# A change to a kernel

A Trainium2 kernel in raw Bass. Each change is traced through the code before it is run; then its result is given, and at the end why.

## The inputs

From the reference program:

~~~python
D_MODEL = 1024
BATCH = 1
SEQ = 256
DEPTH = 2
DEC_BATCH = 8
DEC_SEQ = 8
PAST_LEN = 1024
PAGE_SIZE = 128
HEAD_DIM = 64
ATTN_W = D_MODEL // 2
N_Q_HEADS = ATTN_W // HEAD_DIM
N_KV_HEADS = N_Q_HEADS // 4
Q_GROUP = N_Q_HEADS // N_KV_HEADS
KV_W = N_KV_HEADS * HEAD_DIM
WINDOW = 128
BLOCK = 128
ROT_DIM = HEAD_DIM // 4
ROPE_THETA = 500000.0
SSM_W = D_MODEL - ATTN_W
SSM_GROUP_CH = 16
N_SSM_GROUPS = SSM_W // SSM_GROUP_CH
SSM_STATE = 64
DT_MIN = 1e-3
DT_MAX = 1e-1
MIX_W = ATTN_W + SSM_W
IN_W = ATTN_W + 2 * KV_W + ATTN_W + 2 * SSM_W
SPLIT_IDX = (ATTN_W, ATTN_W + KV_W, ATTN_W + 2 * KV_W, 2 * ATTN_W + 2 * KV_W,
             2 * ATTN_W + 2 * KV_W + SSM_W)
EPS = 1e-6
NEG_INF = -1e30
kernel_name = "hymba_swa_sink_s5_adaln_step"
~~~

The reference program's inputs, by name, type and shape:

~~~text
x_prompt: float32 [1, 256, 1024]
x_sample: float32 [8, 8, 1024]
cache_k: float32 [2, 8, 128, 2, 64]
cache_v: float32 [2, 8, 128, 2, 64]
state_ssm_re: float32 [2, 8, 32, 64]
state_ssm_im: float32 [2, 8, 32, 64]
c_prompt: float32 [1, 1024]
c_sample: float32 [8, 1024]
norm_g: float32 [2, 1024]
w_ada: float32 [2, 1024, 3072]
b_ada: float32 [2, 3072]
w_in: float32 [2, 1024, 2304]
attn_sinks: float32 [2, 8]
ssm_a_re: float32 [2, 32, 64]
ssm_a_im: float32 [2, 32, 64]
ssm_log_dt: float32 [2, 32]
ssm_b_re: float32 [2, 32, 64, 16]
ssm_b_im: float32 [2, 32, 64, 16]
ssm_c_re: float32 [2, 32, 16, 64]
ssm_c_im: float32 [2, 32, 16, 64]
ssm_d: float32 [2, 32, 16]
w_glu: float32 [2, 512, 512]
b_glu: float32 [2, 512]
w_out: float32 [2, 1024, 1024]
final_g: float32 [1024]
~~~

## The kernel

This version passes the check below. Parts that the changes do not touch are left out, as marked.

~~~python
from contextlib import ExitStack
import numpy as np
import concourse.bass as bass
from concourse import mybir
from concourse.alu_op_type import AluOpType as ALU
F32 = mybir.dt.float32
F32R = mybir.dt.float32r
ACT = mybir.ActivationFunctionType
AX = mybir.AxisListType
P = 128
D = 1024
KT = D // P
DEPTH = 2
SEQ = 256
# ... lines 15 to 17 left out
TOK = SEQ + NS
J = TOK // T
JP = SEQ // T
PAD = 16
NPAIR = 2 * J + PAD
HD = 64
NQ = 4
KV = 2
WIN = 128
COL_K, COL_V, COL_ZA, COL_U, COL_ZS = 512, 640, 768, 1280, 1792
NI = 16
GC = 16
NST = 64
G = 2 * NI
MT = 4
# ... lines 33 to 35 left out
CT = 1 + NB
# ... lines 37 to 53 left out
AROW = 32
# ... lines 55 to 58 left out
QUADS = ((("q1", 1, 0), ("za0", 1, 1), ("za2", 0, 4), ("zs0", 1, 2), ("zs3", 0, 5), ("out3", 1, 3)),
         (("za2", 1, 4), ("zs3", 1, 5)))
QUAD_LOADS = ({"q1": 0, "za2": 1, "zs0": 2, "zs3": 3, "glu1": 4, "out5": 5}, {"za0": 0, "glu1": 1})
EARLY = (["ss0", "ss1", "u0", "u1"], ["u2", "u3", "u0", "u1"])
EARLY_AT = "out3"
CACHES_AT = "q1"
SKEW_AT = (["zs1"] * T,
           ["za1", "za1", "za2", "za2", "za3", "za3", "zs0", "zs0"])
GATES_AT = (8, 12)
HL = 2
def chunk_units(x):
    return [f"ss{4 * x + n}" if x < 4 else f"gate{4 * x - 16 + n}" for n in range(4)]
# ... lines 71 to 77 left out
PROJ_LAYER = ([f"u{m}" for m in range(4)] + [f"q{m}" for m in range(4)] + ["k", "v"]
              + [f"za{m}" for m in range(4)] + [f"zs{m}" for m in range(4)]
              + [f"glu{m}" for m in range(4)] + [f"out{m}" for m in range(8)])
LAST_PROJ_JOBS = ["yT4", "yT5"]
LAST_JOBS = ["yT0", "yT1", "yT2", "rmsF", "yT3"]
# ... lines 83 to 89 stand in the diff
def work_jobs():
# ... lines 91 to 101 stand in the diff
        jobs += [(l, x) for x in (("kcT0", "kcT1", "rope3", "rope4", "vT", "K0") if l == 0 else
                                  ("kcT0", "kcT1", "K0", "rope3", "rope4", "vT"))]
        if ahead:
            jobs.append((l + 1, "at1"))
        jobs += [(l, x) for x in ("ktok", "sc00", "sc01", *[f"y{n}" for n in range(4)],
                                  "sc10", "sc11", "sc12", "sc13", "ss0", "ss1", "at4", "state")]
        if ahead:
            jobs.append((l + 1, "at2"))
        jobs += [(l, x) for x in ("PT0", "PT1", "PT2", "PT3", "at5", "PT4", "PT5", "PTc", "PTn", "pv0", "pv1", "pvs")]
        if ahead:
            jobs.append((l + 1, "at3"))
    return jobs + [(DEPTH, job) for job in LAST_JOBS]
def constants():
# ... lines 115 to 121 left out
    for kv in range(KV):
# ... lines 123 to 141 left out
class Ring:
    def __init__(self, banks, filled, emptied, jobs):
        self.banks, self.n = banks, len(banks)
        self._filled, self._emptied = filled, emptied
        self.place = {job: q for q, job in enumerate(jobs)}
# ... lines 147 to 149 left out
    def bank(self, l, job):
        return self.banks[self._at(l, job)[0]]
# ... lines 152 to 154 left out
    def ready(self, l, job):
        b, k = self._at(l, job)
        return self._filled[b], k + 1
    def taken(self, l, job):
        b, k = self._at(l, job)
        return self._emptied[b], k + 1
    def filled(self, l, job):
        return self._filled[self._at(l, job)[0]]
    def emptied(self, l, job):
        return self._emptied[self._at(l, job)[0]]
class Steps:
    def __init__(self, eng, sem):
        self.eng, self.sem, self.n = eng, sem, 0
    def add(self, ins):
        self.n += 1
        ins.then_inc(self.sem, 1)
    def wait(self):
        self.eng.wait_ge(self.sem, self.n)
    def restart(self):
        if self.n:
            self.wait()
# ... lines 176 to 197 left out
def build(nc, a, out):
    ctx = ExitStack()
    with ctx:
        def sb(name, shape, dt=F32):
            return ctx.enter_context(nc.sbuf_tensor(name, shape, dt))
        def sem(name):
            return ctx.enter_context(nc.semaphore(name))
# ... lines 205 to 238 left out
        WB = R2[:, :].rearrange("p (n r i q) -> p n r i q", n=4, r=2, i=4)
# ... lines 240 to 244 left out
        h0 = R3[:, 1024:1024 + 2 * P].rearrange("p (r q) -> p r q", r=2)
# ... lines 246 to 268 left out
        stage = hn[:, :, :].rearrange("p a b -> p (a b)")[:, 0:4 * P].rearrange("p (n q) -> p n q", n=4)
        ga = sb("ga", [P, MT, TOK])
        gs = sb("gs", [P, MT, TOK])
# ... lines 272 to 278 left out
        epsb = sb("epsb", [P, 1])
        warm = sb("warm", [P, 1])
        sm = sb("sm", [P, 3, 5, 8])
# ... lines 282 to 334 left out
        kv_stored, state_stored, cache_copied, y_stored = (sem(n) for n in
                                                            ("kv_stored", "state_stored", "cache_copied", "y_stored"))
# ... lines 337 to 339 left out
        work = Ring(banks[3:8], [sem(f"work_filled{b}") for b in range(5)],
                    [sem(f"work_emptied{b}") for b in range(5)], work_jobs())
        def normed_at(l, k):
            return (norm_done, l * (KT - 1) + k + 1) if k < KT - 1 else work.taken(l, "rb")
# ... lines 344 to 349 stand in the diff
        ssm_exp = sem("ssm_exp")
        ssm_val = sem("ssm_val")
        ssm_ready = sem("ssm_ready")
        x_ready = sem("x_ready")
# ... lines 354 to 363 left out
        max_ready, p_exp, p_ready = sem("max_ready"), sem("p_exp"), sem("p_ready")
# ... lines 365 to 371 left out
        def _(sp):
# ... lines 373 to 375 left out
            def load(l, unit):
# ... lines 377 to 382 left out
                if kind in ("ss", "gate"):
                    sp.dma_start(dst.rearrange("p (k c) -> p k c", k=2), ada_rows(l, kind, m)).then_inc(landed, 16)
                elif kind in ("q", "za"):
                    for kv in reversed(range(KV)):
                        c0 = (0 if kind == "q" else COL_ZA) + kv * NQ * HD + m * HD
                        src = a["w_in"][l, :, c0:c0 + HD].rearrange("(k p) c -> p k c", p=P)
                        sp.dma_start(tiles[:, :, kv * HD:(kv + 1) * HD], src).then_inc(landed, 16)
# ... lines 390 to 393 left out
                elif kind == "glu":
                    src = a["w_glu"][l, :, m * 2 * P:(m + 1) * 2 * P].rearrange("(k p) c -> p k c", p=P)
                    sp.dma_start(dst.rearrange("p (k c) -> p k c", k=MT), src).then_inc(landed, 16)
                else:
                    for kv in range(KV):
                        r0 = kv * NQ * HD
                        src = a["w_out"][l, r0:r0 + NQ * HD, m * P:(m + 1) * P].rearrange("(k p) c -> p k c", p=HD)
                        sp.dma_start(tiles[kv * HD:(kv + 1) * HD, 0:MT, :], src).then_inc(landed, 16)
                    src = a["w_out"][l, MT * P:, m * P:(m + 1) * P].rearrange("(k p) c -> p k c", p=P)
                    sp.dma_start(tiles[:, MT:KT, :], src).then_inc(landed, 16)
            def caches(l):
                own = slice(l, l + 1)
# ... lines 406 to 408 left out
                for r, name in enumerate(("state_ssm_re", "state_ssm_im")):
                    src = a[name][own].rearrange("o b (i h) p -> (o b i) (h p)", h=2)
                    sp.dma_start(h0[:, r, :], src).then_inc(h0_in, 16)
# ... lines 412 to 415 left out
            def skew(l, s):
                if s == 0:
                    sp.wait_ge(zeros_set, 4)
                    sp.wait_ge(*work.taken(l, "K0"))
# ... lines 420 to 438 left out
            def y_turns(l):
                for n in range(4):
                    sp.wait_ge(*work.taken(l, f"y{n}"))
                for t in range(1, T, 2):
                    sp.dma_start(y_dram[:, :, t, :].rearrange("g c j -> c g j"), Ysb[t * GC:(t + 1) * GC])\
                        .then_inc(y_out, 16)
                sp.wait_ge(y_out, (l + 1) * 128)
                sp.wait_ge(skew_in, (l + 1) * 2 * T * 16)
# ... lines 447 to 452 stand in the diff
                    .then_inc(vcache_in, 16)
            sp.dma_start(crow[0:1, :], a["c_prompt"]).then_inc(cond_in, 16)
            sp.dma_start(crow[1:CT, :], a["c_sample"]).then_inc(cond_in, 16)
            for name, r0, r1 in (("norm_g", R_G, R_BADA), ("b_ada", R_BADA, R_BGLU), ("b_glu", R_BGLU, R_D)):
# ... lines 457 to 475 left out
            load(0, "u1")
# ... lines 477 to 488 left out
            for own, unit in UNITS[14:]:
# ... lines 490 to 496 left out
                if unit == "k":
                    u_turns(l)
                if unit in QUAD_LOADS[l]:
                    load_quad(l, QUAD_LOADS[l][unit])
# ... lines 501 to 512 stand in the diff
                return nc.tensor.matmul(out_, lhsT, rhs, start=start, stop=stop, skip_group_check=free)
            pe.wait_ge(const_in, 16)
            pe.wait_ge(silu_r, 1)
            b = work.bank(0, "cT")
            for k in range(KT):
# ... lines 518 to 535 left out
            def turn_inputs_B():
                pe.wait_ge(b_in, 16 * 2)
                for n in range(2):
                    b = proj.bank(0, f"BT{n}")
                    for c in range(8):
                        src = Braw[:, n * 8 + c:2048:GC]
                        ins = nc.tensor.transpose(b[:, c * 64:(c + 1) * 64], src, ident[0:64, 0:64])
# ... lines 543 to 552 left out
            def turn_sinks():
# ... lines 554 to 556 left out
                mm(b[:, 0:DEPTH * KV], sel, sinkc, True, True).then_inc(sinks_turned, 1)
            def sum_squares(l, job, layers):
# ... lines 559 to 562 left out
                for rows, tile, t0 in ((slice(0, P), 0, 0), (slice(0, P), 1, P), (slice(0, NS), 2, SEQ),
                                       (slice(NS, P), 2, SEQ)):
                    o, toks = work.bank(l, job)[rows, tile:tile + 1], slice(t0, t0 + rows.stop - rows.start)
# ... lines 566 to 568 left out
            def spread_root(l):
                pe.wait_ge(rstd_done, l + 1)
                pe.wait_ge(*work.room(l, "rb"))
                for tile, rows in enumerate((P, P, NS)):
                    ins = mm(work.bank(l, "rb")[:, tile * P:tile * P + rows],
                             rstd[0:rows, 0, tile:tile + 1].to_broadcast([rows, P]), ident[0:rows, 0:rows], True, True)
                ins.then_inc(work.filled(l, "rb"), 1)
            def modulation(l, unit):
# ... lines 577 to 581 left out
                src = place(l, unit)
# ... lines 583 to 588 left out
            def turn_modulation(l, x):
                pe.wait_ge(*ada.taken(l, f"am{x}"))
# ... lines 591 to 613 left out
            def project_two(l, jobs, tiles):
                first = tiles[0] == 0
                for job, k in [(job, k) for k in tiles for job in jobs] if first else \
# ... lines 617 to 620 left out
                    if first or job == jobs[0]:
                        pe.wait_ge(h_ready, l * KT + k + 1)
                    ins = split_passes(proj.bank(l, job)[:, 0:TOK], job, k, slice(k * P, (k + 1) * P), k,
# ... lines 624 to 626 left out
            def rope(l, n):
# ... lines 628 to 631 left out
                pe.wait_ge(*proj.taken(l, f"q{n}" if n < 4 else "k"))
                mm(work.bank(l, job)[:, 0:TOK], rot, qraw[:, n % 2, :], True, True).then_inc(work.filled(l, job), 1)
            def turn_B(l, n):
                job, r, q = f"WB{n}", n % 2, n // 2
                pe.wait_ge(*work.room(l, job))
                pe.wait_ge(wb_ready, l * 8 + n + 1)
                b = work.bank(l, job)
                for i in range(4):
                    ins = nc.tensor.transpose(b[:, i * P:(i + 1) * P], WB[:, q, r, i, :], ident)
                ins.then_inc(work.filled(l, job), 1)
            def values(l):
                pe.wait_ge(*proj.taken(l, "v"))
# ... lines 644 to 648 left out
            for l in range(DEPTH):
                if l == 0:
                    pe.wait_ge(*work.taken(0, "cT"))
                    for m in range(4):
                        modulation(0, f"ss{m}")
                    sum_squares(0, "rms", 1)
# ... lines 655 to 663 left out
                    project_two(0, ("u0", "u1"), range(4))
                    for m in range(12, 16):
                        modulation(0, f"ss{m}")
                        if m == 13:
                            turn_modulation(0, 2)
                    turn_modulation(0, 3)
                    project_two(0, ("u0", "u1"), range(4, KT))
# ... lines 671 to 679 stand in the diff
                    turn_B(l, n)
                for m in range(2, 4):
                    project(l, f"u{m}")
                for n in TURNED_AFTER[l].get("u3", ()):
                    turn_B(l, n)
                for m in range(4):
# ... lines 686 to 689 left out
                    for n in TURNED_AFTER[l].get(f"q{m}", ()):
                        turn_B(l, n)
                    if m == 2:
                        pe.wait_ge(h0_in, l * 32 + 32)
                        pe.wait_ge(*work.room(l, "h0"))
                        for r in range(2):
                            ins = nc.tensor.transpose(work.bank(l, "h0")[:, r * P:(r + 1) * P], h0[:, r, :], ident)
                        ins.then_inc(work.filled(l, "h0"), 1)
# ... lines 698 to 700 left out
                for n in range(8):
                    job, r, q = f"S{n}", n % 2, n // 2
                    pe.wait_ge(*work.room(l, job))
                    pe.wait_ge(*work.taken(l, f"WB{n}"))
                    for i in range(4):
                        g = 2 * (4 * q + i)
                        ins = mm(work.bank(l, job)[:, i * NPAIR:(i + 1) * NPAIR], WB[:, q, r, i, :],
# ... lines 708 to 742 left out
                pe.wait_ge(*work.taken(l, "rope4"))
# ... lines 744 to 794 left out
                for kv in range(KV):
# ... lines 796 to 798 left out
                    pe.wait_ge(*work.taken(l, "kcT0"))
                    pe.wait_ge(*work.taken(l, "kcT1"))
# ... lines 801 to 810 left out
                pe.wait_ge(*work.room(l, "state"))
# ... lines 812 to 818 left out
                ins.then_inc(work.filled(l, "state"), 1)
                pe.wait_ge(*work.taken(l, "vT"))
# ... lines 821 to 825 left out
                def turn_probabilities(tiles):
                    for n in tiles:
# ... lines 828 to 830 left out
                        for i in range(NQ):
                            src = P0[:, kv, i, :] if n < 2 else P1[:, kv, i, (n // 2 - 1) * P:(n // 2) * P]
# ... lines 833 to 861 left out
                for job, parts in (("pv0", ((0, 0),)), ("pv1", ((1, 0), (2, 1)))):
                    pe.wait_ge(*work.room(l, job))
                    for n, _ in parts:
                        for kv in range(KV):
                            pe.wait_ge(*work.taken(l, f"PT{2 * n + kv}"))
# ... lines 867 to 872 left out
                pe.wait_ge(*work.taken(l, "PTc"))
                pe.wait_ge(*work.taken(l, "PTn"))
# ... lines 875 to 919 left out
        def _(act):
# ... lines 921 to 927 left out
            def first_rows(tiles):
                for k in tiles:
                    act.wait_ge(*work.ready(0, f"xT{k}"))
                    fn(xT[:, k, :], work.bank(0, f"xT{k}")[:, 0:TOK], ACT.Copy).then_inc(work.emptied(0, f"xT{k}"), 1)
                    act.wait_ge(*work.taken(0, f"xT{k}"))
# ... lines 933 to 935 left out
            def inputs_B():
                for n in range(2):
                    act.wait_ge(*proj.ready(0, f"BT{n}"))
                    src = proj.bank(0, f"BT{n}")[:, :].rearrange("p (c w) -> p w c", c=8)
                    for r in range(2):
                        dst = Bsb[:, :, r, :, n * 8:(n + 1) * 8]
                        ins = fn(dst, src[:, r * W:(r + 1) * W, :].rearrange("p (l i) c -> p l i c", l=DEPTH), ACT.Copy)
                        if r == 1:
                            ins.then_inc(proj.emptied(0, f"BT{n}"), 1)
                        else:
                            step.add(ins)
            def inputs_C():
                for n in range(4):
                    l, r = n // 2, n % 2
                    act.wait_ge(*work.ready(0, f"CT{n}"))
                    for h in range(2):
                        rows = slice(h * NST, (h + 1) * NST)
                        src = work.bank(0, f"CT{n}")[rows, :].rearrange("p (i h c) -> p i h c", h=2, c=GC)[:, :, h, :]
                        ins = fn(Csb[rows, l, r], src, ACT.Copy, scale=(-1.0 if r else 1.0))
                        if h == 1:
                            ins.then_inc(work.emptied(0, f"CT{n}"), 1)
                        else:
                            step.add(ins)
                step.wait()
# ... lines 960 to 965 left out
            fn(zz[:, 3, :], rowsT[:, P + 2 * W:P + 3 * W], ACT.Exp).then_inc(ssm_val, 1)
            act.wait_ge(ssm_exp, 2)
            fn(zz[:, 6, :], zz[:, 4, :], ACT.Exp).then_inc(ssm_val, 1)
            def hi_part(l, n):
                unit = DENSE[n]
                act.wait_ge(loaded_of(l, unit), loads_at(l, unit))
                if n >= HL or l:
                    before, old = (l, DENSE[n - HL]) if n >= HL else (l - 1, DENSE[n - HL])
                    if old.startswith("glu"):
                        act.wait_ge(*proj.ready(before, f"glu{2 * int(old[3:]) + 1}"))
                    else:
                        act.wait_ge(*proj.ready(before, old))
                fn(w_hi[:, n % HL, :], place(l, unit), ACT.Copy).then_inc(hi_done, 1)
            def root(l, job):
                act.wait_ge(*work.ready(l, job))
                fn(rstd[:, 0, 0:3], work.bank(l, job)[:, 0:3], ACT.Sqrt, bias=epsb[:, 0:1]).then_inc(rstd_raw, 1)
            act.wait_ge(mean_set, 3)
            def modulation_rows(l, x):
                unit = f"ss{4 * x + 3}" if x < 4 else f"gate{4 * x - 13}"
# ... lines 985 to 988 left out
                    act.wait_ge(*work.ready(before, f"at{job[2:]}"))
                fn(arow_of(l, x), ada.bank(l, f"am{x}")[:, :], ACT.Copy).then_inc(ada.emptied(l, f"am{x}"), 1)
            def fetch_table():
                step.add(fn(warm[:, 0:1], epsb[:, 0:1], ACT.Sqrt))
# ... lines 993 to 998 stand in the diff
                    ssm_sines()
                    modulation_rows(0, 1)
# ... lines 1001 to 1018 stand in the diff
                        if k >= 2:
                            act.wait_ge(h_ready, l * KT + k - 1)
                        fn(hf[:, k % 2, 0:SEQ], xn(k)[:, 0:SEQ], ACT.Identity,
                           scale=mod[:, KT + k, 0:1], bias=mod[:, k, 0:1]).then_inc(hp_done, 1)
                    for k in (pair, pair + 1):
                        act.wait_ge(hs_done, l * KT + k + 1)
                        act.wait_ge(hp_done, l * KT + k + 1)
                        fn(h_hi[:, k, :], hf[:, k % 2, :], ACT.Copy).then_inc(hhi_done, 1)
                for m in range(4):
                    act.wait_ge(*proj.ready(l, f"u{m}"))
                    fn(u_sb[:, m], proj.bank(l, f"u{m}")[:, 0:TOK].rearrange("p (j t) -> p t j", t=T), ACT.Copy)\
                        .then_inc(proj.emptied(l, f"u{m}"), 1)
                    hi_part(l, m + 2)
                    act.wait_ge(*proj.taken(l, f"u{m}"))
                    act.dma_start(u_dram[m * 8:(m + 1) * 8].rearrange("g c t j -> (g c) (t j)"),
                                  u_sb[:, m].rearrange("p t j -> p (t j)")).then_inc(u_out, 16)
                    if (l, m) == (0, 1):
# ... lines 1036 to 1038 left out
                        for h in range(2):
                            rows = slice(h * NST, (h + 1) * NST)
                            fn(Bblk[rows, :, :, h, :], Bbar[rows], ACT.Copy).then_inc(blocks_set, 1)
                    for n in TURNED_AFTER[l].get(f"u{m}", ()):
                        turned_B(n)
                def raw_rows(n, job):
                    act.wait_ge(*proj.ready(l, job))
                    if n >= 2:
                        act.wait_ge(*work.taken(l, f"rope{n - 2}"))
                    fn(qraw[:, n % 2, :], proj.bank(l, job)[:, 0:TOK], ACT.Copy).then_inc(proj.emptied(l, job), 1)
                for m in range(4):
# ... lines 1050 to 1052 left out
                    hi_part(l, 6 + m)
                    for n in TURNED_AFTER[l].get(f"q{m}", ()):
                        turned_B(n)
# ... lines 1056 to 1060 left out
                for n in range(8):
                    job, r, q = f"S{n}", n % 2, n // 2
                    act.wait_ge(*work.ready(l, job))
                    for h in range(2):
                        rows = slice(h * NST, (h + 1) * NST)
                        src = work.bank(l, job)[rows, 0:4 * NPAIR].rearrange(
                            "p (i x) -> p i x", i=4)[:, :, h * J:(h + 1) * J]
                        ins = fn(Ssb[rows, r, 4 * q:4 * q + 4, :], src, ACT.Copy)
                        if h == 1:
                            ins.then_inc(work.emptied(l, job), 1)
                        else:
                            step.add(ins)
                for n in range(2):
                    act.wait_ge(*work.ready(l, f"kcT{n}"))
                    fn(kcT[:, 4 * n:4 * n + 4, :], work.bank(l, f"kcT{n}")[:, :].rearrange("p (b w) -> p b w", b=4),
                       ACT.Copy).then_inc(work.emptied(l, f"kcT{n}"), 1)
                def kernel_rows():
                        act.wait_ge(*work.ready(l, "K0"))
                        for q in range(4):
                            ins = fn(Ksb[0:2 * GC, 4 * q:4 * q + 4, :],
                                     work.bank(l, "K0")[q * 2 * GC:(q + 1) * 2 * GC, :].rearrange("p (n x) -> p n x", n=4),
                                     ACT.Copy)
                            if q == 3:
                                ins.then_inc(work.emptied(l, "K0"), 1)
                            else:
                                step.add(ins)
                        step.wait()
# ... lines 1088 to 1090 left out
                hi_part(l, 10)
                raw_rows(5, "v")
                hi_part(l, 11)
                act.wait_ge(*work.ready(l, "vT"))
                step.add(fn(vtok[:, 0:2, :], work.bank(l, "vT")[:, 0:2 * P].rearrange("p (n q) -> p n q", n=2), ACT.Copy))
                fn(vtok[0:NS, 2, :], work.bank(l, "vT")[0:NS, 2 * P:3 * P], ACT.Copy).then_inc(work.emptied(l, "vT"), 1)
                def gate(n, job):
                    act.wait_ge(*proj.ready(l, job))
                    if n >= 2:
                        before = f"za{n - 2}" if n - 2 < 4 else f"zs{n - 6}"
                        act.wait_ge(*proj.taken(l, before))
                    fn(ez[:, n % 2, :], proj.bank(l, job)[:, 0:TOK], ACT.Tanh, scale=0.5).then_inc(gate_tanh, 1)
                own = slice(l, l + 1)
                for m in range(2):
                    gate(m, f"za{m}")
                    if m == 0 and l + 1 < DEPTH:
                        modulation_rows(l + 1, 1)
                    hi_part(l, 12 + m)
# ... lines 1109 to 1111 left out
                step.add(fn(ktok[:, 0, :], work.bank(l, "ktok")[:, 0:P], ACT.Copy))
                fn(ktok[0:NS, 1, :], work.bank(l, "ktok")[0:NS, P:2 * P], ACT.Copy).then_inc(work.emptied(l, "ktok"), 1)
                step.wait()
                act.wait_ge(*work.taken(l, "ktok"))
                for prompt, sample, src, new in ((out[2], out[6], ktok, 1), (out[3], out[7], vtok, 2)):
                    act.dma_start(prompt[own].rearrange("o b w v d -> (o b w) (v d)"), src[:, new - 1, :])\
                        .then_inc(kv_stored, 16)
                    act.dma_start(sample[own, :, WIN - T:WIN].rearrange("o b t v d -> (o b) t (v d)"),
                                  src[0:NS, new, :]).then_inc(kv_stored, 16)
                for m in range(2, 4):
                    gate(m, f"za{m}")
# ... lines 1123 to 1137 stand in the diff
                    act.wait_ge(*work.ready(l, f"y{n}"))
                    src = work.bank(l, f"y{n}")[:, 0:4 * NPAIR].rearrange("p (q x) -> p q x", q=4)[:, :, 0:2 * J]
                    fn(Ysb[:, 8 * n:8 * n + 8, :].rearrange("p (q h) j -> p q (h j)", h=2), src, ACT.Copy).then_inc(work.emptied(l, f"y{n}"), 1)
                def gelu_square(m):
                    act.wait_ge(y1_ready, l * MT + m + 1)
                    if m >= 2:
                        act.wait_ge(yg_ready, l * MT + m - 1)
                    fn(ge[:, m % 2, :], ycp[:, m, :], ACT.Square).then_inc(y_sq, 1)
                def gelu_tanh(m):
                    act.wait_ge(y_arg, l * MT + m + 1)
                    fn(ge[:, m % 2, :], ge[:, m % 2, :], ACT.Tanh, scale=GELU_A * GELU_B).then_inc(y_tanh, 1)
                def gelu_hi(m):
                    act.wait_ge(yg_ready, l * MT + m + 1)
                    fn(h_hi[:, MT + m, :], yg[:, m, :], ACT.Copy, scale=0.5).then_inc(yghi, 1)
                def turned_probabilities(n):
                    act.wait_ge(*work.ready(l, f"PT{n}"))
                    fn(PT[:, n // 2, n % 2, :], work.bank(l, f"PT{n}")[:, :], ACT.Copy)\
                        .then_inc(work.emptied(l, f"PT{n}"), 1)
                for n in range(4):
                    act.wait_ge(*work.taken(l, f"y{n}"))
                for t in range(0, T, 2):
                    act.dma_start(y_dram[:, :, t, :].rearrange("g c j -> c g j"), Ysb[t * GC:(t + 1) * GC])\
# ... lines 1160 to 1194 stand in the diff
                act.wait_ge(state_stored, (l + 1) * 64)
                modulation_rows(l, 5)
                hi_part(l, 19)
                for n in range(4):
                    turned_probabilities(n)
                for pair in ((0, 1), (2, 3)):
                    for m in pair:
                        act.wait_ge(*proj.ready(l, f"glu{m}"))
                        if m < 2:
                            act.wait_ge(*proj.taken(l, f"zs{2 + m}"))
                        else:
                            act.wait_ge(gated, l * MT + m - 1)
                        fn(ez[:, m % 2, :], proj.bank(l, f"glu{m}")[:, 0:TOK], ACT.Tanh, scale=0.5,
                           bias=hbglu[:, l, m:m + 1]).then_inc(proj.emptied(l, f"glu{m}"), 1)
                    if pair[0] == 0:
                        hi_part(l, 20)
# ... lines 1211 to 1213 left out
                fn(PTc, work.bank(l, "PTc")[:, :].rearrange("p (v b q) -> p v b q", v=KV, b=2), ACT.Copy)\
                    .then_inc(work.emptied(l, "PTc"), 1)
                act.wait_ge(*work.ready(l, "PTn"))
                fn(PTn[0:NS], work.bank(l, "PTn")[0:NS, :].rearrange("p (v b q) -> p v b q", v=KV, b=2), ACT.Copy)\
                    .then_inc(work.emptied(l, "PTn"), 1)
                for m in range(MT):
                    act.wait_ge(gated, l * MT + m + 1)
                    fn(h_hi[:, MT + m, :], gs[:, m, :], ACT.Copy, scale=0.125).then_inc(mixhi, 1)
                hi_part(l, 21)
                for job, toks in (("pv0", slice(0, P)), ("pv1", slice(P, SEQ)), ("pvs", slice(SEQ, TOK))):
                    act.wait_ge(*work.taken(l, job))
                    fn(h_hi[:, 0:MT, toks], ga[:, :, toks], ACT.Copy, scale=0.5).then_inc(mixhi, 1)
                for m in range(8):
                    if m < 6:
                        hi_part(l, 22 + m)
                    elif m == 6 and l + 1 < DEPTH:
                        hi_part(l + 1, 0)
# ... lines 1231 to 1238 left out
                if l + 1 < DEPTH:
                    hi_part(l + 1, 1)
                act.wait_ge(kv_stored, (l + 1) * 64)
                step.wait()
# ... lines 1243 to 1245 left out
            for half in range(2):
                cols = slice(half * 512, (half + 1) * 512)
                for tile in range(3):
                    n, rows = 3 * half + tile, P if tile < 2 else NS
                    if n % 2 == 0:
                        ring = output_ring(n)
                        act.wait_ge(*ring.ready(DEPTH, f"yT{n}"))
                        fn(ybuf[0:rows, tile, cols], ring.bank(DEPTH, f"yT{n}")[0:rows, :], ACT.Copy,
                           scale=rstd[0:rows, 0, tile:tile + 1]).then_inc(ring.emptied(DEPTH, f"yT{n}"), 1)
                for n in range(3 * half, 3 * half + 3):
                    act.wait_ge(*output_ring(n).taken(DEPTH, f"yT{n}"))
# ... lines 1257 to 1261 left out
        def _(dve):
# ... lines 1263 to 1265 left out
            def own(ins):
                step.add(ins)
                step.wait()
            v.memset(mean[:, :], 1.0 / D).then_inc(mean_set, 1)
            v.memset(epsb[:, :], EPS).then_inc(mean_set, 1)
# ... lines 1271 to 1279 left out
            ts(cT[:, :, 0:CT], work.bank(0, "cT")[:, 0:KT * CT].rearrange("p (k c) -> p k c", c=CT), 0.5, None, ALU.mult)\
                .then_inc(work.emptied(0, "cT"), 1)
            dve.wait_ge(*work.ready(0, "rowsT"))
            step.add(cp(rowsT[:, 0:R_END], work.bank(0, "rowsT")[:, 0:R_END]))
            cp(rowsT[:, P:P + 3 * W], work.bank(0, "rowsT")[:, P:P + 3 * W]).then_inc(work.emptied(0, "rowsT"), 1)
            step.wait()
            dve.wait_ge(*work.taken(0, "rowsT"))
# ... lines 1287 to 1299 left out
            dve.wait_ge(*work.taken(0, "rowsT"))
            step.wait()
# ... lines 1302 to 1321 left out
            def newton(n):
# ... lines 1323 to 1327 left out
                stt(t, work.bank(l, job)[:, 0:3], EPS, t, ALU.add, ALU.mult).then_inc(work.emptied(l, job), 1)
                dve.wait_ge(*work.taken(l, job))
                stt(r, t, 1.5, y, ALU.add, ALU.mult).then_inc(rstd_done, 1)
            def lo_part(l, n):
                unit = DENSE[n]
                dve.wait_ge(hi_done, l * len(DENSE) + n + 1)
                tt(w_lo[:, n % HL, :], place(l, unit), w_hi[:, n % HL, :].bitcast(F32), ALU.subtract)\
                    .then_inc(used_of(l, unit), 1)
# ... lines 1336 to 1339 left out
            def modulation_of(l, x):
                c = (ADA_SS + ADA_GATE)[x]
                dst = mod[:, 4 * c:4 * c + 4, :]
                dve.wait_ge(*work.ready(l, f"at{x}"))
                src = work.bank(l, f"at{x}")[:, :].rearrange("p (q j c) -> p q c j", j=4, c=AROW)[:, :, 0:CT, :]
                v.tensor_reduce(dst, src, AX.X, ALU.add).then_inc(work.emptied(l, f"at{x}"), 1)
                dve.wait_ge(*work.taken(l, f"at{x}"))
                bias = small[:, l, S_BADA + 4 * c:S_BADA + 4 * c + 4].unsqueeze(2).to_broadcast([P, 4, CT])
                if c in (2, 3):
                    own(tt(dst, dst, bias, ALU.add))
                    g = small[:, l, S_G + 4 * (c - 2):S_G + 4 * (c - 1)].unsqueeze(2).to_broadcast([P, 4, CT])
                    stt(dst, dst, 1.0, g, ALU.add, ALU.mult).then_inc(mod_ready, 1)
                else:
                    tt(dst, dst, bias, ALU.add).then_inc(mod_ready, 1)
            def powers():
# ... lines 1355 to 1394 left out
                step.wait()
                cp(zz[:, 0, 0:1], zz[:, 0, 1:2]).then_inc(ssm_ready, 1)
                dve.wait_ge(ssm_ready, 1)
            def inputs_scaled():
                dve.wait_ge(*proj.taken(0, "BT1"))
# ... lines 1400 to 1424 left out
            def outputs_summed():
                for n in range(4):
                    dve.wait_ge(*work.taken(0, f"CT{n}"))
# ... lines 1428 to 1449 left out
            step.wait()
            own(ts(hbglu[:, :, :], small[:, :, S_BGLU:S_BGLU + MT], 0.5, None, ALU.mult))
            for l in range(DEPTH):
                step.restart()
                cur = small[:, l, :]
                def normed(tiles):
                    for k in tiles:
                        tt(xn(k), xT[:, k, :], work.bank(l, "rb")[:, 0:TOK], ALU.mult)\
                            .then_inc(norm_done if k < KT - 1 else work.emptied(l, "rb"), 1)
# ... lines 1459 to 1461 left out
                dve.wait_ge(*work.ready(l, "rb"))
# ... lines 1463 to 1470 left out
                for pair in range(0, KT, 2):
# ... lines 1472 to 1478 left out
                    dve.wait_ge(mod_ready, (2 if pair < 4 else 4) if l == 0 else l * 6 + 4)
# ... lines 1480 to 1484 left out
                    step.wait()
# ... lines 1486 to 1492 left out
                if l == 0:
# ... lines 1494 to 1499 left out
                    cp(small[:, :, S_SINKS:S_SINKS + KV],
                       ada.bank(0, "sinks")[:, 0:DEPTH * KV].rearrange("p (l s) -> p l s", l=DEPTH))\
                        .then_inc(ada.emptied(0, "sinks"), 1)
# ... lines 1503 to 1507 left out
                def rope(n):
                    job = f"rope{n}"
                    if n:
                        dve.wait_ge(*work.taken(l, f"rope{n - 1}"))
                    dve.wait_ge(*proj.taken(l, f"q{n}" if n < 4 else "k"))
# ... lines 1513 to 1515 left out
                    if n < 4:
                        step.add(tt(qT[:, n, :], rt[:, 0, 0:SEQ], rt[:, 1, 0:SEQ], ALU.add))
                        tt(qs[:, :, n, :], samples(rt[:, 0, :]), samples(rt[:, 1, :]), ALU.add)\
                            .then_inc(work.emptied(l, job), 1)
                    else:
                        tt(kT[:, :], rt[:, 0, :], rt[:, 1, :], ALU.add).then_inc(work.emptied(l, job), 1)
                lo_part(l, 6)
                for m in range(3):
                    if m < 2:
                        lo_part(l, 7 + m)
                    else:
                        dve.wait_ge(*work.ready(l, "h0"))
                        cp(Hst[:, :, :, JP:J], work.bank(l, "h0")[:, 0:2 * P].rearrange(
                            "p (r b i) -> p r i b", r=2, b=NB)).then_inc(work.emptied(l, "h0"), 1)
# ... lines 1530 to 1540 left out
                dve.wait_ge(*work.taken(l, "h0"))
                dve.wait_ge(*work.taken(l, "S7"))
                step.wait()
# ... lines 1544 to 1555 left out
                def silu(n, job, dst):
                    dve.wait_ge(gate_tanh, l * 8 + n + 1)
                    stt(dst, ez[:, n % 2, :], 1.0, proj.bank(l, job)[:, 0:TOK], ALU.add, ALU.mult).then_inc(proj.emptied(l, job), 1)
# ... lines 1559 to 1564 left out
                for k in range(1, JP // 2):
# ... lines 1566 to 1569 left out
                    step.wait()
# ... lines 1571 to 1593 left out
                if l + 1 < DEPTH:
                    modulation_of(l + 1, 1)
                for n in (2, 3):
                    silu(n, f"za{n}", ga[:, n, :])
                    lo_part(l, 12 + n)
                def masked(job, dst, mask, n):
                    dve.wait_ge(*work.ready(l, job))
                    src = work.bank(l, job)[:, 0:n * dst.shape[2]].rearrange("p (i k) -> p i k", i=n)
                    tt(dst, src, mask, ALU.add).then_inc(work.emptied(l, job), 1)
                def maximum(g):
                    buf, n = ((P0, NQ), (P1, NQ), (Ps, 2))[g]
                    job = ("sc01", "sc13", "ss1")[g]
                    dve.wait_ge(*work.taken(l, job))
                    x = KV * n
                    sink = (cur[:, S_SINKP:S_SINKP + 8] if g < 2
                            else cur[:, S_SINKS:S_SINKS + KV].unsqueeze(2).to_broadcast([P, KV, 2]))
                    s = [sm[:, g, q, 0:x] if g < 2 else sm[:, g, q, 0:x].rearrange("p (v b) -> p v b", v=KV)
                         for q in range(5)]
                    own(v.tensor_reduce(sm[:, g, 0, 0:x].rearrange("p (v i) -> p v i", v=KV), buf, AX.X, ALU.max))
# ... lines 1613 to 1615 left out
                def normalize(g):
                    buf, n = ((P0, NQ), (P1, NQ), (Ps, 2))[g]
                    x = KV * n
                    dve.wait_ge(p_exp, l * 3 + g + 1)
                    own(tt(sm[:, g, 2, 0:x], sm[:, g, 2, 0:x], sm[:, g, 3, 0:x], ALU.add))
                    own(v.reciprocal(sm[:, g, 4, 0:x], sm[:, g, 2, 0:x]))
                    r = sm[:, g, 4, 0:x].rearrange("p (v i) -> p v i", v=KV).unsqueeze(3)\
                        .to_broadcast([P, KV, n, buf.shape[3]])
                    tt(buf, buf, r, ALU.mult).then_inc(p_ready, 1)
                dve.wait_ge(fin_ready, l + 1)
                for kv in range(KV):
# ... lines 1627 to 1632 left out
                for kv in range(KV):
# ... lines 1634 to 1639 left out
                    stt(e, e, 1.0 / GELU_A, ycp[:, m, :], ALU.add, ALU.mult).then_inc(y_arg, 1)
                def gelu_product(m):
                    dve.wait_ge(y_tanh, l * MT + m + 1)
                    stt(yg[:, m, :], ge[:, m % 2, :], 1.0, ycp[:, m, :], ALU.add, ALU.mult).then_inc(yg_ready, 1)
                def gelu_lo(m):
# ... lines 1645 to 1661 stand in the diff
                gelu_product(0)
# ... lines 1663 to 1681 stand in the diff
                        dve.wait_ge(*proj.taken(l, f"glu{m}"))
                        own(stt(e, e, 1.0, yg[:, m, :], ALU.add, ALU.mult))
                        dst = gs[:, m, :].rearrange("p (j t) -> p t j", t=T)
# ... lines 1685 to 1690 stand in the diff
                        .then_inc(mix_ready, 1)
                heads = (("pv0", slice(0, P)), ("pv1", slice(P, SEQ)), ("pvs", slice(SEQ, TOK)))
                for job, toks in heads:
                    dve.wait_ge(*work.ready(l, job))
                    if job != "pvs":
                        tt(ga[:, :, toks], work.bank(l, job)[:, :].rearrange("p (i q) -> p i q", i=NQ), ga[:, :, toks],
                           ALU.mult).then_inc(work.emptied(l, job), 1)
                    else:
                        g4 = ga[:, :, toks].rearrange("p i (b t) -> p i b t", b=NB)
                        tt(g4, work.bank(l, job)[:, 0:NS * NQ].rearrange("p (b i t) -> p i b t", b=NB, i=NQ), g4,
                           ALU.mult).then_inc(work.emptied(l, job), 1)
                lo_part(l, 21)
                for n, (job, toks) in enumerate(heads):
                    dve.wait_ge(*work.taken(l, job))
# ... lines 1705 to 1708 left out
                for m in range(8):
# ... lines 1710 to 1716 left out
                    tt(rt[:, 0, 0:NS].rearrange("p (b t) -> p b t", b=NB), samples(b[:, 0:TOK]),
                       per_sample(2 * KT + m), ALU.mult).then_inc(proj.emptied(l, job), 1)
                    dve.wait_ge(*proj.taken(l, job))
                    tt(xT[:, m, SEQ:TOK], xT[:, m, SEQ:TOK], rt[:, 0, 0:NS], ALU.add).then_inc(x_ready, 1)
                    if m < 6:
                        lo_part(l, 22 + m)
                    elif m == 6 and l + 1 < DEPTH:
                        lo_part(l + 1, 0)
                    if m == 5 and l + 1 < DEPTH:
                        modulation_of(l + 1, 3)
                    if m:
                        add_square(m - 1, (l + 1) * KT + m)
                if l + 1 < DEPTH:
                    lo_part(l + 1, 1)
# ... lines 1731 to 1733 left out
            for n in (1, 3, 5):
# ... lines 1735 to 1737 left out
                ts(ybuf[0:rows, tile, half * 512:(half + 1) * 512], ring.bank(DEPTH, f"yT{n}")[0:rows, :],
                   rstd[0:rows, 0, tile:tile + 1], None, ALU.mult).then_inc(ring.emptied(DEPTH, f"yT{n}"), 1)
        @block.gpsimd
        def _(pool):
            step = Steps(pool, pool_step)
            tt = nc.gpsimd.tensor_tensor
            def own(ins):
                step.add(ins)
                step.wait()
# ... lines 1747 to 1757 left out
            def prepare(l):
# ... lines 1759 to 1782 left out
                step.wait()
# ... lines 1784 to 1845 left out
~~~

## The check

Each version is built for the chip and then run in the instruction-level simulator with its race detector on. The run must end, and the outputs must be finite and agree with the reference within bounds. A version can fail by a data race, a semaphore race, a deadlock, NaN or inf, wrong values, a read of memory that it has not written, or a refusal by the build. The simulator fills memory that was never written with NaN and refuses most reads of bytes that still belong to an earlier tile.

## Change 1, to the kernel above

~~~diff
--- before.py
+++ after.py
@@ -83,7 +83,7 @@
 AM_JOBS = [(0, f"am{x}") for x in range(4)] + [(own, f"am{x}") for own, x in CHUNKS]
 ADA_JOBS = AM_JOBS[:4] + [(0, "sinks")] + AM_JOBS[4:]
 TURNED_AFTER = ({"u3": (0, 1, 2, 3), "q0": (4, 5), "q1": (6,), "q2": (7,)},
-                {"rms": (0, 1, 2, 3), "u1": (4, 5), "q1": (6,), "q2": (7,)})
+                {"out7": (0, 1), "rms": (2, 3), "rb": (4, 5), "u1": (6, 7)})
 def proj_jobs():
     return ([(0, "BT0"), (0, "BT1")] + [(l, job) for l in range(DEPTH) for job in PROJ_LAYER]
             + [(DEPTH, job) for job in LAST_PROJ_JOBS])
@@ -91,11 +91,14 @@
     jobs = [(0, "cT")] + [(0, f"xT{k}") for k in range(4)] + [(0, "rowsT")] + [(0, f"xT{k}") for k in range(4, KT)]
     for l in range(DEPTH):
         ahead = l + 1 < DEPTH
-        jobs += [(l, "rms"), (l, "rb")]
         if l == 0:
+            jobs += [(l, "rms"), (l, "rb")]
             jobs += [(0, f"at{x}") for x in range(4)] + [(0, f"CT{n}") for n in range(4)]
-        jobs += [(l, x) for x in ("WB0", "WB1", "WB2", "WB3", "WB4", "WB5", "rope0", "WB6", "rope1", "WB7", "h0",
-                                  "rope2")]
+            jobs += [(l, x) for x in ("WB0", "WB1", "WB2", "WB3", "WB4", "WB5", "rope0", "WB6", "rope1", "WB7", "h0",
+                                      "rope2")]
+        else:
+            jobs += [(l, x) for x in ("WB0", "WB1", "rms", "WB2", "WB3", "rb", "WB4", "WB5", "WB6", "WB7", "rope0",
+                                      "rope1", "h0", "rope2")]
         if ahead:
             jobs.append((l + 1, "at0"))
         jobs += [(l, f"S{n}") for n in range(8)]
@@ -344,6 +347,7 @@
         def output_ring(n):
             return proj if f"yT{n}" in LAST_PROJ_JOBS else work
         dve_step, act_step, pool_step = sem("dve_step"), sem("act_step"), sem("pool_step")
+        staged = sem("staged")
         silu_c, silu_r = sem("silu_c"), sem("silu_r")
         sinks_in = sem("sinks_in")
         ldt_wide = sem("ldt_wide")
@@ -447,6 +451,14 @@
                 for m in range(MT):
                     sp.dma_start(ycp[:, m, :], y_dram[m * 8:(m + 1) * 8].rearrange("g c t j -> (g c) (t j)"))\
                         .then_inc(y_back, 16)
+            def states(l):
+                own = slice(l, l + 1)
+                sp.wait_ge(staged, (l + 1) * 2)
+                for r in range(2):
+                    sp.dma_start(out[8 + r][own].rearrange("o b (i h) p -> (o b i) (h p)", h=2), stage[:, r, :])\
+                        .then_inc(state_stored, 16)
+                    sp.dma_start(out[4 + r][own].rearrange("o b (i h) p -> (o b i) (h p)", h=2), stage[0:NI, 2 + r, :])\
+                        .then_inc(state_stored, 16)
             def cached_values(l):
                 sp.wait_ge(*work.ready(l, "y3"))
                 sp.dma_start(vc, a["cache_v"][l:l + 1].rearrange("o b w v d -> w (o b) (v d)"))\
@@ -501,12 +513,14 @@
                 if unit == "zs3":
                     y_turns(l)
                     cached_values(l)
+                    states(l)
                 if unit == CACHES_AT:
                     caches(l)
                 for s in range(T):
                     if SKEW_AT[l][s] == unit:
                         skew(l, s)
             sp.wait_ge(cache_copied, DEPTH * 32)
+            sp.wait_ge(state_stored, DEPTH * 64)
         @block.tensor
         def _(pe):
             def mm(out_, lhsT, rhs, start, stop, free=False):
@@ -671,9 +685,13 @@
                     turn_inputs_C()
                     turn_sinks()
                 else:
+                    for n in TURNED_AFTER[l]["out7"]:
+                        turn_B(l, n)
                     sum_squares(l, "rms", l + 1)
+                    for n in TURNED_AFTER[l]["rms"]:
+                        turn_B(l, n)
                     spread_root(l)
-                    for n in TURNED_AFTER[l]["rms"]:
+                    for n in TURNED_AFTER[l]["rb"]:
                         turn_B(l, n)
                     project_two(l, ("u0", "u1"), range(KT))
                 for n in TURNED_AFTER[l].get("u1", ()):
@@ -993,6 +1011,13 @@
             fetch_table()
             for l in range(DEPTH):
                 step.restart()
+                def turned_B(n):
+                    act.wait_ge(*work.ready(l, f"WB{n}"))
+                    src = work.bank(l, f"WB{n}")[:, :].rearrange("p (i q) -> p i q", i=4)
+                    fn(WB[:, n // 2, n % 2], src, ACT.Copy)\
+                        .then_inc(work.emptied(l, f"WB{n}"), 1)
+                for n in TURNED_AFTER[l].get("out7", ()):
+                    turned_B(n)
                 root(l, "rms")
                 if l == 0:
                     modulation_rows(0, 0)
@@ -1001,18 +1026,12 @@
                     inputs_B()
                     hi_part(0, 0)
                     hi_part(0, 1)
-                def turned_B(n):
-                    act.wait_ge(*work.ready(l, f"WB{n}"))
-                    src = work.bank(l, f"WB{n}")[:, :].rearrange("p (i q) -> p i q", i=4)
-                    fn(WB[:, n // 2, n % 2], src, ACT.Copy)\
-                        .then_inc(work.emptied(l, f"WB{n}"), 1)
                 for pair in range(0, KT, 2):
                     if l == 0 and pair == 4:
                         modulation_rows(0, 2)
                         modulation_rows(0, 3)
-                    if pair < 6:
-                        for n in TURNED_AFTER[l].get("rms", ())[pair:pair + 2]:
-                            turned_B(n)
+                    for n in TURNED_AFTER[l].get({0: "rms", 2: "rb"}.get(pair), ()):
+                        turned_B(n)
                     act.wait_ge(mod_ready, (2 if pair < 4 else 4) if l == 0 else l * 6 + 4)
                     for k in (pair, pair + 1):
                         act.wait_ge(*normed_at(l, k))
@@ -1123,15 +1142,16 @@
                     hi_part(l, 12 + m)
                     if m == 2:
                         modulation_rows(l, 4)
-                def exponentials(g):
+                def exponentials(g, heads=range(KV)):
                     buf, n = ((P0, NQ), (P1, NQ), (Ps, 2))[g]
                     act.wait_ge(max_ready, l * 3 + g + 1)
-                    for v in range(KV):
+                    for v in heads:
                         for i in range(n):
                             x = v * n + i
                             fn(buf[:, v, i, :], buf[:, v, i, :], ACT.Exp, scale=SCALE, bias=sm[:, g, 1, x:x + 1],
                                accum_out=sm[:, g, 2, x:x + 1])
-                    fn(sm[:, g, 3, 0:KV * n], sm[:, g, 3, 0:KV * n], ACT.Exp).then_inc(p_exp, 1)
+                    if KV - 1 in heads:
+                        fn(sm[:, g, 3, 0:KV * n], sm[:, g, 3, 0:KV * n], ACT.Exp).then_inc(p_exp, 1)
                 exponentials(0)
                 act.wait_ge(fin_ready, l + 1)
                 for n in range(4):
@@ -1160,35 +1180,32 @@
                         .then_inc(y_out, 16)
                 act.wait_ge(*work.ready(l, "at4"))
                 act.wait_ge(*work.ready(l, "state"))
-                step.add(fn(stage[:, 0:2, :], work.bank(l, "state")[:, 0:2 * P].rearrange("p (r q) -> p r q", r=2), ACT.Copy))
+                fn(stage[:, 0:2, :], work.bank(l, "state")[:, 0:2 * P].rearrange("p (r q) -> p r q", r=2), ACT.Copy)\
+                    .then_inc(staged, 1)
                 fn(stage[0:NI, 2:4, :], work.bank(l, "state")[0:NI, 2 * P:4 * P].rearrange("p (r q) -> p r q", r=2),
-                   ACT.Copy).then_inc(work.emptied(l, "state"), 1)
-                step.wait()
-                act.wait_ge(*work.taken(l, "state"))
-                for r in range(2):
-                    act.dma_start(out[8 + r][own].rearrange("o b (i h) p -> (o b i) (h p)", h=2), stage[:, r, :])\
-                        .then_inc(state_stored, 16)
-                    act.dma_start(out[4 + r][own].rearrange("o b (i h) p -> (o b i) (h p)", h=2), stage[0:NI, 2 + r, :])\
-                        .then_inc(state_stored, 16)
-                exponentials(1)
+                   ACT.Copy).then_inc(staged, 1)
+                act.wait_ge(staged, (l + 1) * 2)
+                step.add(fn(warm[:, 0:1], epsb[:, 0:1], ACT.Copy))
                 gate(4, "zs0")
                 hi_part(l, 16)
+                gelu_square(0)
+                gelu_square(1)
+                exponentials(1, (0,))
+                gelu_tanh(0)
+                gelu_tanh(1)
+                gate(5, "zs1")
+                hi_part(l, 17)
                 if l + 1 < DEPTH:
                     act.wait_ge(state_stored, (l + 1) * 64)
                     modulation_rows(l + 1, 2)
-                gelu_square(0)
-                gelu_square(1)
-                exponentials(2)
-                gate(5, "zs1")
-                hi_part(l, 17)
-                gelu_tanh(0)
-                gelu_tanh(1)
                 gelu_square(2)
                 gelu_square(3)
+                exponentials(1, (1,))
+                gelu_tanh(2)
+                gelu_tanh(3)
                 gate(6, "zs2")
                 hi_part(l, 18)
-                gelu_tanh(2)
-                gelu_tanh(3)
+                exponentials(2)
                 gate(7, "zs3")
                 for m in range(MT):
                     gelu_hi(m)
@@ -1645,17 +1662,17 @@
                     dve.wait_ge(yghi, l * MT + m + 1)
                     stt(h_lo[:, MT + m, :], yg[:, m, :], 0.5, h_hi[:, MT + m, :].bitcast(F32), ALU.mult,
                         ALU.subtract).then_inc(yglo, 1)
-                silu(4, "zs0", gs[:, 0, :])
-                lo_part(l, 16)
-                modulation_of(l, 4)
                 dve.wait_ge(y_back, (l + 1) * 64)
                 dve.wait_ge(kv_stored, (l + 1) * 64)
                 for m in range(MT):
                     stt(ycp[:, m, :], u_sb[:, m].rearrange("p t j -> p (t j)"), cur[:, S_D + m:S_D + m + 1],
                         ycp[:, m, :], ALU.mult, ALU.add).then_inc(y1_ready, 1)
+                silu(4, "zs0", gs[:, 0, :])
+                lo_part(l, 16)
                 dve.wait_ge(y1_ready, (l + 1) * MT)
                 gelu_argument(0)
                 gelu_argument(1)
+                modulation_of(l, 4)
                 normalize(0)
                 silu(5, "zs1", gs[:, 1, :])
                 lo_part(l, 17)
@@ -1663,19 +1680,18 @@
                 gelu_product(1)
                 gelu_argument(2)
                 gelu_argument(3)
-                normalize(1)
                 silu(6, "zs2", gs[:, 2, :])
                 lo_part(l, 18)
+                gelu_product(2)
+                gelu_product(3)
                 if l + 1 < DEPTH:
                     modulation_of(l + 1, 2)
-                gelu_product(2)
-                gelu_product(3)
+                normalize(1)
                 silu(7, "zs3", gs[:, 3, :])
                 for m in range(MT):
                     gelu_lo(m)
                 lo_part(l, 19)
                 normalize(2)
-                modulation_of(l, 5)
                 for pair in ((0, 1), (2, 3)):
                     for m in pair:
                         e = ez[:, m % 2, :]
@@ -1685,6 +1701,7 @@
                         tt(dst, dst, e.rearrange("p (t j) -> p t j", t=T), ALU.mult).then_inc(gated, 1)
                     if pair[0] == 0:
                         lo_part(l, 20)
+                        modulation_of(l, 5)
                 for m in range(MT):
                     dve.wait_ge(mixhi, l * 7 + 1 + m)
                     stt(h_lo[:, MT + m, :], gs[:, m, :], 0.125, h_hi[:, MT + m, :].bitcast(F32), ALU.mult, ALU.subtract)\
~~~

### Trace

1. Hunks in diff order.
   - `TURNED_AFTER[1]`: keys become `out7` (0,1), `rms` (2,3), `rb` (4,5), `u1` (6,7).
   - `work_jobs`: layer 1 order becomes WB0, WB1, rms, WB2, WB3, rb, WB4..WB7, rope0, rope1, h0, rope2. This touches bank placement in the five-bank `work` ring.
   - New semaphore `staged`.
   - New SP function `states(l)`: stores `stage` to `out[4+r]` and `out[8+r]` and increments `state_stored`.
   - SP calls `states(l)` at `zs3` and waits `state_stored` at the end.
   - PE: turn_B calls around `sum_squares` and `spread_root` in layer 1.
   - ACT: `turned_B` is defined earlier and called before `root`; the pair loop uses keys `rms` and `rb`.
   - ACT: `exponentials` takes a range of heads.
   - ACT: the `stage` copies increment `staged`; four DMAs, a `step.wait()` and the `work.taken(l, "state")` wait go; a `warm` copy is added; gelu, gate and exponential calls are reordered.
   - DVE: `silu(4)`, `modulation_of(l, 4)`, `normalize(1)`, `modulation_of(l, 5)` and others move.

2. Job list against PE order in layer 1. PE issues WB0, WB1, rms, WB2, WB3, rb, WB4, WB5, then u0 and u1, then WB6, WB7. The list has the same order, and both old and new lists hold 14 entries here, so later layer 1 jobs keep their positions. The rope calls of PE sit in left-out lines, but h0 is issued at `m == 2`, and rope0, rope1, h0, rope2 is the order layer 0 uses when its WB jobs are struck out.

3. Does the new start of layer 1 block itself? With five banks, the jobs before WB0 are PTn, pv0, pv1, pvs, at3. WB0 needs PTn emptied, WB1 pv0, rms pv1, WB2 pvs, WB3 at3, rb WB0, WB4 WB1, WB5 rms, WB6 WB2, WB7 WB3. ACT empties WB0 and WB1 before `root(l, "rms")`, so rb finds WB0 empty. At pair 0 ACT empties WB2 and WB3, which PE issued before `spread_root`. At pair 2 it waits for WB4 and WB5, which PE issues before `project_two` and which need only WB1 and rms. No cycle appears. The `wb_ready` increments come from left-out Pool lines, so when `prepare(1)` finishes is not shown.

4. SP order: can `states(l)` stall loads that ACT needs to reach the staging? It waits `staged >= (l + 1) * 2`. ACT does the staging after the y copies and after `work.ready(l, "at4")`. The rows of at4 come from `modulation_rows(l, 4)`, which ACT runs at `m == 2` of the za loop, before the copies of y0..y3 that `y_turns` already waits for. The loads for chunk 4 therefore precede this point. ACT issues its half of the `y_out` DMAs before it waits for state. SP is not held by this wait alone.

5. The stage handshake. Two ACT copies each increment `staged` by 1, giving 2 in layer 0 and 4 in layer 1, and SP waits for 2 and 4. Four DMAs of 16 each give 64 per layer, which matches `state_stored, (l + 1) * 64`. The later wait before `modulation_rows(l, 5)` is kept. The data handshake holds.

6. The other role of the removed increment. The old second copy ended with `.then_inc(work.emptied(l, "state"), 1)`. The new one ends with `.then_inc(staged, 1)`. The question is who now empties the bank of `state`. PE increments only `work.filled(l, "state")`. After the copies ACT has `act.wait_ge(staged, (l + 1) * 2)` and then `step.add(fn(warm[:, 0:1], epsb[:, 0:1], ACT.Copy))`. `Steps.add` does `ins.then_inc(self.sem, 1)`, where the semaphore is ACT's step semaphore and not a ring semaphore. The rest of the ACT block stands in full in the diff through `gate(7, "zs3")`, and none of it touches the state job. The passing code waited for `work.taken(l, "state")`, which is k+1 on that bank, right after this one increment, so the count rested on exactly that increment.

7. Which waits see the missing count? In layer 0 the list after state reads (1, at2), PT0, PT1, PT2, PT3. PT3 is five places on and shares the bank. Let state be use k of bank b. Before it `_emptied[b]` is k, and the copies should take it to k+1. It now stays at k. PT3 is use k+1, so `taken(0, "PT3")` asks for k+2.
   - If `turn_probabilities` waits for room (its lines 828 to 830 are left out), PE stops at PT3 wanting k+1.
   - If it does not, ACT's `turned_probabilities(3)` increments once and reaches k+1. PE then runs into the printed loop for `pv1`: parts (1, 0) with kv = 1 give `pe.wait_ge(*work.taken(l, "PT3"))`, wanting k+2.

8. Could a later user of the bank supply the missing increment? Five places after PT3 comes PTn (at5, PT4, PT5, PTc, PTn). Its increment by ACT would lift the count, but `normalize` and the ring protocol allow it only after PE has filled PTn in that same bank, and its room wait likely asks for k+2 as well. Lines 152 to 154 are left out. Even if PTn got through, the bank would stay one short: its own `pe.wait_ge(*work.taken(l, "PTn"))` is printed before the sample heads, asks for k+3, and would see at most k+2. The shortage cannot be made up, since every job increments once.

9. Does anything stop or misread earlier in layer 0? ACT now runs gate(4), squares 0 and 1, half of exponentials(1), tanh 0 and 1, gate(5). DVE runs the `ycp` products, silu(4), arguments 0 and 1, at4, normalize(0), silu(5), product 0. Squares 0 and 1 need `y1_ready`, which DVE gives before it waits for any tanh. `gelu_square(2)` needs `yg_ready` 1 from product 0, and gate(5) precedes it on ACT, so silu(5) passes. Arguments 2 and 3 precede silu(6) on DVE, and tanh 2 and 3 precede gate(6) on ACT. Nothing crosses.

10. Remaining moves. The split exponentials write disjoint heads of `P1`, and `p_exp` rises once per group, since `KV - 1 in heads` is true only for the part (1,) or the full range. at4 is emptied later, but its bank is next wanted by PT2 in layer 0 and by PT3 in layer 1, after which nothing on the path to `modulation_of(l, 4)` depends. at5 is emptied after the first glu pair, before the heads loop; its bank is next wanted by pv0. The `warm` write is counted by `step`, and the earlier use was followed by `step.restart()`.

11. Weighing. The new order in layer 1 and the SP stores hold as far as printed. The certain fault is the lost increment of `work.emptied(0, "state")`. It is independent of schedule, and it is met in layer 0 at PT3, or at the latest at the printed waits before pv1 and for PTn. PE then waits for ever, with ACT and DVE waiting for the pv jobs behind it. No data are misread before that, because the missing count only holds PE back. The forecast is a hang.

Verdict before the run: it deadlocks (chance of passing: 3 in 100).

### Result

The version deadlocked.

~~~text
DeadlockException: Deadlock detected!
simulate(): machine quiescent with 38 timeline(s) still parked — deadlock:
  core 0 I-1611: parked on SemWait { wait: SyncWait { sync_type: semaphore, id: 164, ant_name: Some("work_emptied2"), wait_mode: sem_ge_imm, wait_value: Some(13), wait_reg: None }, receive_overhead_ns: 29 }
  core 0 I-256: parked on SemWait { wait: SyncWait { sync_type: semaphore, id: 207, ant_name: Some("gated"), wait_mode: sem_ge_imm, wait_value: Some(4), wait_reg: None }, receive_overhead_ns: 0 }
  core 0 I-3756: parked on SemWait { wait: SyncWait { sync_type: semaphore, id: 159, ant_name: Some("work_filled2"), wait_mode: sem_ge_imm, wait_value: Some(14), wait_reg: None }, receive_overhead_ns: 8 }
  core 0 I-4935: parked on SemWait { wait: SyncWait { sync_type: semaphore, id: 153, ant_name: Some("proj_emptied0"), wait_mode: sem_ge_imm, wait_value: Some(11), wait_reg: None }, receive_overhead_ns: 7 }
[cut]
~~~

## Trying a fix

Steps 6 and 7 found it. With five banks, `state` likely is use 12 of bank 2: `work_emptied2` lacks its thirteenth increment, PE wants 13 for PT3, and ACT wants `work_filled2` 14. The message is cut. Both stage copies must precede the release, so the `warm` copy carries it.

~~~diff
--- before.py
+++ after.py
@@ -1186,5 +1186,5 @@
                    ACT.Copy).then_inc(staged, 1)
                 act.wait_ge(staged, (l + 1) * 2)
-                step.add(fn(warm[:, 0:1], epsb[:, 0:1], ACT.Copy))
+                fn(warm[:, 0:1], epsb[:, 0:1], ACT.Copy).then_inc(work.emptied(l, "state"), 1)
                 gate(4, "zs0")
                 hi_part(l, 16)
~~~

The `warm` copy follows the wait for both `staged` increments, so one increment per layer releases a bank already read in full. The step count is kept by `add`, so it shrinks consistently. The write of `warm` is ordered before later ACT work through PT3's fill. The new order in layer 1, the later `modulation_of` calls and left-out waits may hide a second fault, but the traced order shows none. Chance of passing: 80 in 100.

The patched version passed the check.

The run confirms that this increment was the missing one, and layer 1's new order passes with it; nothing was run on a chip. The patch cures the fault: the `warm` copy follows both `staged` increments, so the bank is released once per layer, after both copies. Through `PT3`'s fill the write of `warm` is ordered only before the ACT work that follows that wait, not before `gate(4, "zs0")` and the calls up to it; the later writes of `warm` come after it, which is enough. No part of the change is given up. That `PT3` waits for room rests on left-out lines.

## Why change 1 failed

The deciding rule comes from the code: each ring job owes one increment of its bank's emptied semaphore. Before the change the second `stage` copy paid it with `.then_inc(work.emptied(l, "state"), 1)`, and ACT then waited for `work.taken(l, "state")`. A chip would hang too (not run): the Trainium skill's page on debugging hangs lists unsatisfiable semaphore waits as a cause.

The trace in hindsight. The forecast was right, and by the true cause. Step 6 decided it, and step 7 followed it to `PT3`. Numbering `work_jobs()` from 0 puts layer 0's `state` at place 62 and `PT3` at 67. With the banks filled in turn, k is 12, so "PE stops at PT3 wanting k+1" means 13, the printed value. Steps 2, 8 and 10 recount correctly: 14 entries on both sides, `PTn` at 72 in bank 2, `at4` followed by `PT2` in layer 0 and by `PT3` in layer 1, `at5` by `pv0`.

Step 7 left two branches open because the room wait is not printed; the message fits the first. The end of step 11 is false: ACT and DVE do not wait for the pv jobs. ACT waits for the fill of `PT3` itself, `work_filled2` 14, in `turned_probabilities(3)`, and since ACT runs the glu tanh calls only after that, DVE stops at `glu0`, before its loop over the heads. Step 3 left the timing of `prepare(1)` unseen; the failing run stopped in layer 0, but the patched version passed with the new layer 1 order unchanged.

To carry over. When a change moves a completion increment from a ring's emptied semaphore to a new one, look for another instruction that still releases that bank. If there is none, count the next job that uses the bank against the value it will see.
